# A change to a kernel

A Trainium2 kernel in raw Bass. Each change is traced through the code before it is run; then its result is given, and at the end why.

## The inputs

From the reference program:

~~~python
D_MODEL = 1024
BATCH = 1
SEQ = 256
DEPTH = 1
ROPE_THETA = 10000.0
NORM_EPS = 1e-6
Q_BLOCK = 128
MLA_HEADS = 8
MLA_NOPE_DIM = 64
MLA_ROPE_DIM = 32
MLA_QK_DIM = MLA_NOPE_DIM + MLA_ROPE_DIM
MLA_V_DIM = 64
MLA_Q_LORA = 768
MLA_KV_LORA = 256
MLA_WIDTH = MLA_HEADS * MLA_V_DIM
DIFF_HEADS = 4
DIFF_HEAD_DIM = 64
DIFF_V_DIM = 2 * DIFF_HEAD_DIM
DIFF_WIDTH = DIFF_HEADS * DIFF_V_DIM
N_BRANCHES = 2
IN_WIDTH = MLA_Q_LORA + MLA_KV_LORA + MLA_ROPE_DIM + 3 * DIFF_WIDTH + N_BRANCHES * D_MODEL
N_EXPERTS = 32
TOP_K = 4
D_EXPERT = D_MODEL
SWIGLU_ALPHA = 1.702
SWIGLU_LIMIT = 7.0
kernel_name = 'hybrid_mla_diffattn_gated_moe'
~~~

The reference program's inputs, by name, type and shape:

~~~text
x: float32 [1, 256, 1024]
attn_norm: float32 [1, 1024]
w_in: float32 [1, 1024, 4640]
mla_q_lat_norm: float32 [1, 768]
mla_kv_lat_norm: float32 [1, 256]
mla_w_uq: float32 [1, 768, 768]
mla_w_ukv: float32 [1, 256, 1024]
mla_q_norm: float32 [1, 96]
mla_k_norm: float32 [1, 96]
diff_q_norm: float32 [1, 64]
diff_k_norm: float32 [1, 64]
diff_lambda_q1: float32 [1, 64]
diff_lambda_k1: float32 [1, 64]
diff_lambda_q2: float32 [1, 64]
diff_lambda_k2: float32 [1, 64]
diff_subln: float32 [1, 128]
w_branch_mla: float32 [1, 512, 1024]
w_branch_diff: float32 [1, 512, 1024]
w_out: float32 [1, 1024, 1024]
ffn_norm: float32 [1, 1024]
w_router: float32 [1, 1024, 32]
b_router: float32 [1, 32]
w_mlp1: float32 [1, 32, 1024, 2048]
b_mlp1: float32 [1, 32, 2048]
w_mlp2: float32 [1, 32, 1024, 1024]
b_mlp2: float32 [1, 32, 1024]
~~~

## The kernel

This version passes the check below. Parts that the changes do not touch are left out, as marked.

~~~python
import math
from contextlib import ExitStack
import numpy as np
import concourse.bass as bass
from concourse import mybir
F32 = mybir.dt.float32
F32R = mybir.dt.float32r
I32 = mybir.dt.int32
ALU = mybir.AluOpType
ACT = mybir.ActivationFunctionType
AX = mybir.AxisListType
P = 128
SEQ, D = 256, 1024
NM = SEQ // P
KD = D // P
# ... lines 16 to 18 left out
Q_LORA, KV_LORA = 768, 256
KQ, KKV = Q_LORA // P, KV_LORA // P
# ... lines 21 to 24 left out
E, TOP_K, F = 32, 4, D
# ... lines 26 to 28 left out
PAIRS = E // 2
JOBS = ROUNDS * PAIRS
COLS = ROUNDS * E + 2
O_Q, O_KV = 0, Q_LORA
# ... lines 33 to 35 left out
HALF = 512
RING, SLOT = 12, 2048
HEAD_RING = 8
BUFFERS = RING - 1 - HEAD_RING
HEAD_HOMES, HI_HOMES = (0, 1, 2, 3, 6, 7, 8, 9), (4, 5, 10)
DOUBLE, QUAD = 2 * SLOT, 4 * SLOT
EXTRA = 2
WIDE = RING // 2 + EXTRA
QUADS = WIDE // 2
# ... lines 45 to 51 stand in the diff
FRONT, LAST = FRONT_PAIRS * JOB_CHUNKS, (PAIRS - FRONT_PAIRS) // 2
assert CYCLE % WIDE == 0 and max(ONCE) < FRONT - WIDE and FRONT_PAIRS + 2 * LAST + 1 == PAIRS
BIG = 1e30
QKA_ORDER = (0, 4, 1, 5, 2, 6, 3, 7)
# ... lines 56 to 70 left out
HEAD = head_chunks()
NHEAD = len(HEAD)
FREE_AT = NHEAD - 6, NHEAD - 4, NHEAD - 3, NHEAD - 2, NHEAD, NHEAD
HALF_FREE = {3: NHEAD - 5, 4: NHEAD - 4, 5: NHEAD - 3, 6: NHEAD - 1}
SPLIT = [n for n, c in enumerate(HEAD) if c[0] not in ("w_uq", "w_ukv")]
# ... lines 76 to 101 left out
HEAD_AT = [P * sum(nk * cols for _, _, nk, _, cols in HEAD[:n]) for n in range(NHEAD)]
def chunk_index(matrix, k, c0):
    return next(n for n, (w, k0, nk, c, _) in enumerate(HEAD) if (w, c) == (matrix, c0) and k0 <= k < k0 + nk)
def build(nc, x, x_turned, g_turned, q_lat_norm, kv_lat_norm, b1, b2, head_w, expert_q, rows, out):
    ctx = ExitStack()
    with ctx:
        def sb(name, cols, dt=F32, parts=P):
            return ctx.enter_context(nc.sbuf_tensor(name, [parts, cols], dt))
        sems = {}
        def sem(name):
            if name not in sems:
                sems[name] = ctx.enter_context(nc.semaphore(name))
            return sems[name]
        with nc.sbuf_tensor("ring_s", [P, RING * SLOT], F32R) as ring_s, \
             nc.sbuf_tensor("feat_s", [P, KD * SEQ], F32R) as feat_s, \
# ... lines 117 to 123 left out
        tok_r = sb("tok_r", NM * D)
# ... lines 125 to 138 left out
        v3 = lambda t, a: t.rearrange("p (a b) -> p a b", a=a)
        acc = v3(acc_r[:], NM)
        xn, xT_raw = v3(tok_r[:], NM), v3(tok_r[:], KD)
        featT = v3(feat_s[:], KD), v3(ring_s[:, (RING - 1) * SLOT:RING * SLOT], KD)
# ... lines 143 to 169 left out
        y_sb = late_r[:, DOUBLE:DOUBLE + D]
        fold = sb("fold", E)
        ident, before, ones = sb("ident", P), sb("before", P), sb("ones", P)
# ... lines 173 to 193 left out
        bank = [ctx.enter_context(nc.psum_tensor(f"bank{i}", [P, HALF], F32)) for i in range(8)]
        landed = [sem(f"landed{s}") for s in range(WIDE + len(ONCE))]
        head_landed = [sem(f"head_landed{s}") for s in range(HEAD_RING)]
        ring_used = sem("ring_used")
        extra = [pool_r[:, 0:DOUBLE], pool_r[:, DOUBLE:2 * DOUBLE]]
        once = [gate_r[:], qkT_r[:], late_r[:, 0:DOUBLE]]
        def head_slot(n, cols=SLOT):
            s = HEAD_HOMES[n % HEAD_RING]
            return ring[:, s * SLOT:s * SLOT + cols]
# ... lines 203 to 207 left out
        def split_views(n):
            _, _, nk, _, cols = HEAD[n]
            lo = HEAD_HOMES[n % HEAD_RING] * SLOT
            lo = ring_s[:, lo:lo + nk * cols]
            if n == NHEAD - 2:
                return tok_s[:, 0:nk * cols], lo
            hi = HI_HOMES[(n if n < NHEAD - 2 else n - 2) % BUFFERS] * SLOT
            return ring_s[:, hi:hi + nk * cols], lo
# ... lines 216 to 218 left out
        def load_expert_chunk(eng, n, c, pair):
            half = slice(c % 2 * DOUBLE, (c % 2 + 1) * DOUBLE)
            eng.dma_start(slot(n), expert_q[pair, c // 2, :, half]).then_inc(landed[slot_of(n)], 16)
# ... lines 222 to 225 left out
        tab_v = tab.rearrange("p (m c) -> p m c", m=NM)
        rope_d = qkT_r[:, 3 * D:3 * D + HALF].rearrange("p (m h j c) -> p m h j c", m=NM, h=2, j=4)
        rope_a = qkT_r[:, 3 * D + HALF:3 * D + HALF + HALF // 2].rearrange("p (m h j c) -> p m h j c", m=NM, h=2, j=4)
        nope_gain = qkT_r[:, 3 * D + HALF + HALF // 2:3 * D + HALF + HALF // 2 + NOPE]
# ... lines 230 to 246 stand in the diff
                if n == 6:
                    sp.dma_start(g_qlat, gain(q_lat_norm, Q_LORA)).then_inc(sem("lat_gain_landed"), 16)
                    sp.dma_start(g_kvlat, gain(kv_lat_norm, KV_LORA)).then_inc(sem("lat_gain_landed"), 16)
                if n == 7:
# ... lines 251 to 257 stand in the diff
                part = slice(c % 2 * DOUBLE + a * SLOT, c % 2 * DOUBLE + (a + 1) * SLOT)
                sp.dma_start(slot(n)[:, a * SLOT:(a + 1) * SLOT], expert_q[pair, c // 2, :, part])\
                  .then_inc(landed[slot_of(n)], 16)
            firsts = [n for n in range(NHEAD, NHEAD + FRONT) if n - NHEAD not in ONCE]
            firsts.insert(0, firsts.pop(WIDE - 1))
            for n in firsts:
                place, s_ = ring_place(n), slot_of(n)
                if place >= WIDE:
                    before_n = next(i for i in range(NHEAD, n) if i - NHEAD not in ONCE and ring_place(i) == place - WIDE)
                    if n in HALVED:
                        sp.wait_ge(sem("half_used"), place - WIDE + 1)
                        load_half(n, 0)
                    sp.wait_ge(ring_used, before_n + 1)
                elif s_ == 0:
                    sp.wait_ge(sem("valued"), HD + HA)
                elif s_ == 1:
                    sp.wait_ge(sem("qka_turned"), HA)
                    sp.wait_ge(sem("o_turned"), 4)
                else:
                    if n in HALVED:
                        sp.wait_ge(ring_used, HALF_FREE[s_])
                        load_half(n, 0)
                    sp.wait_ge(ring_used, FREE_AT[s_ - EXTRA])
# ... lines 281 to 284 left out
            def load_pair(i, pair, cycle):
                for c in range(0, JOB_CHUNKS, 2):
                    at = (i * JOB_CHUNKS + c) // 2
                    sp.wait_ge(ring_used, CYCLE * cycle + NHEAD + FRONT + 2 * at + 1 - WIDE + 1)
                    sp.dma_start(quad(at), expert_q[pair, c // 2]).then_inc(landed[quad_slot(at)], 16)
# ... lines 290 to 294 left out
            for c in range(PIECES[0][0]):
                sp.wait_ge(ring_used, NHEAD + FRONT + CYCLE * LAST + c - WIDE + 1)
                half = slice(c % 2 * DOUBLE, (c % 2 + 1) * DOUBLE)
                sp.dma_start(end_home(c), expert_q[PAIRS - 1, c // 2, :, half]).then_inc(landed[end_slot(c)], 16)
            for q, (c, k, nk) in enumerate(PIECES):
                if k == 0:
                    sp.wait_ge(ring_used, NHEAD + FRONT + CYCLE * LAST + c - WIDE + 1)
# ... lines 302 to 304 left out
            sp.wait_ge(sem("counted"), 1)
            most = sp.value_load(fullest_i[0:1, 0:1], min_val=0, max_val=SEQ)
            for i in range(2 * NM):
                m, c = i % 2, slice((i // 2) * HALF, (i // 2 + 1) * HALF)
                sp.wait_ge(sem("acc_added"), 4 * (PAIRS - 1) + i + 1)
                sp.dma_start(out[m * P:(m + 1) * P, c], acc[:, m, c]).then_inc(sem("stored"), 16)
            sp.wait_ge(sem("stored"), 16 * 2 * NM)
            with sp.If(most > SLOTS):
                for c in range(PIECES[0][0], JOB_CHUNKS, 2):
                    sp.sem_inc(landed[end_slot(c)], 16)
                with sp.Fori(1, ROUNDS) as r:
                    with sp.If(most > r * SLOTS):
                        with sp.Fori(0, PAIRS // 2) as j:
                            load_pair(1, 2 * j, r * (PAIRS // 2) + j - (FRONT_PAIRS + 1) // 2)
                            load_pair(0, 2 * j + 1, r * (PAIRS // 2) + j - FRONT_PAIRS // 2)
                        sp.wait_ge(sem("rounds_added"), r)
                        for m in range(NM):
                            sp.dma_start(out[m * P:(m + 1) * P, :], acc[:, m]).then_inc(sem("stored"), 16)
                        sp.wait_ge(sem("stored"), 16 * 2 * NM + 16 * NM * r)
# ... lines 324 to 332 stand in the diff
            pool.memset(weight[:], 0.0).then_inc(sem("const_set"), 1)
            pool.memset(fold[:], 0.0).then_inc(sem("const_set"), 1)
            pool.wait_ge(sem("const_set"), 8)
            pool.affine_select(out=ident[:], in_=ident[:], compare_op=ALU.not_equal, fill=1.0, base=0,
                               pattern=[[-1, P]], channel_multiplier=1).then_inc(sem("ident_ready"), 1)
# ... lines 338 to 342 left out
            for q in range(4):
                pool.affine_select(out=fold[:], in_=fold[:], compare_op=ALU.not_equal, fill=1.0, base=-E * q,
                                   pattern=[[-1, E]], channel_multiplier=1).then_inc(sem("const_set"), 1)
                pool.wait_ge(sem("const_set"), 9 + q)
# ... lines 347 to 378 left out
            for m in range(NM):
# ... lines 380 to 383 left out
                pool.tensor_tensor(t4[:, :, NOPE:NOPE + quarter], a, b, ALU.subtract).then_inc(sem("qka_scaled"), 1)
                pool.tensor_tensor(t4[:, :, NOPE + quarter:], c, d, ALU.add).then_inc(sem("qka_scaled"), 1)
# ... lines 386 to 409 left out
        def _(pe):
            def turn(dst, src, rows=P):
                return pe.transpose(dst, src, ident[0:rows, 0:rows])
            def split_part(banks, n, ks, ms=range(NM)):
                name, k0, nk, _, cols = HEAD[n]
# ... lines 415 to 421 stand in the diff
                        for left, right in ((0, hi), (0, lo), (1, hi)):
                            mm = pe.matmul(banks[m][:, 0:cols], featT[left][:, first + k, m * P:(m + 1) * P], right[:, k - k0, :],
                                           start=(k == 0 and left == 0 and right is hi),
                                           stop=(k == kmax - 1 and left == 1), skip_group_check=True)
                if ks[-1] == k0 + nk - 1 and ms[-1] == NM - 1:
                    mm.then_inc(ring_used, 1)
                elif ks[-1] == kmax - 1 and (name, HEAD[n][3]) == ("w_out", HALF):
                    mm.then_inc(sem("h_first"), 1)
# ... lines 430 to 438 stand in the diff
                return bank[2 * (u % 4)], bank[2 * (u % 4) + 1]
# ... lines 440 to 449 stand in the diff
                b = unit(4 + m)
                pe.wait_ge(sem("lat_ready"), 2 * (m + 1))
                for k in range(KQ + KKV):
                    src = qlat[:, m, k * P:(k + 1) * P] if k < KQ else kvlat[:, m, (k - KQ) * P:(k - KQ + 1) * P]
                    mm = turn(b[k // 4][:, (k % 4) * P:(k % 4 + 1) * P], src)
# ... lines 455 to 460 left out
            def up_part(b, n, k, first, m, c, at, ends):
                hi, lo = (v3(v, HEAD[n][2]) for v in split_views(n))
                for left, right in ((0, hi), (0, lo), (1, hi)):
                    mm = pe.matmul(b, latT[left][:, k, m * P:(m + 1) * P], right[:, at, c],
                                   start=(first and left == 0 and right is hi), stop=(ends and left == 1),
                                   skip_group_check=True)
                return mm
            for i, n in enumerate(UP[:-1]):
# ... lines 469 to 473 left out
                mm.then_inc(ring_used, 1)
# ... lines 475 to 480 left out
            mm.then_inc(ring_used, 1)
# ... lines 482 to 488 left out
            def diff_scores(i):
                if i:
                    pe.wait_ge(sem("scored"), 2 * i)
                for m in range(NM):
                    for a in range(2):
                        half = slice(a * DD, (a + 1) * DD)
                        mm = pe.matmul(bank[a][:, m * P:(2 * m + 1) * P], dqkT[half, i, m * P:(m + 1) * P],
                                       dqkT[half, SUB // 2 + i, 0:(m + 1) * P], start=(m == 0), stop=True,
                                       skip_group_check=True)
                        if m == NM - 1:
                            mm.then_inc(sem("scores"), 1)
            def scores(s):
                pe.wait_ge(sem("scored"), s - 1)
                for m in range(NM):
                    q = qkaT[0:QK_A, s - SUB, m * P:(m + 1) * P]
                    k = qkaT[0:QK_A, HA + s - SUB, 0:(m + 1) * P]
                    mm = pe.matmul(bank[s % 2][:, m * P:(2 * m + 1) * P], q, k, start=(m == 0), stop=True,
                                   skip_group_check=True)
# ... lines 507 to 652 left out
            def logits(m):
                pe.wait_ge(sem("partial_copied"), m + 1)
                pe.matmul(bank[5][:, m * E:(m + 1) * E], partial[:, m * P:(m + 1) * P], fold[:],
                          start=True, stop=True, skip_group_check=True).then_inc(sem("logits"), 1)
# ... lines 657 to 665 left out
            def start_u(f, j, start=True):
                pe.wait_ge(sem("pick_ready"), j + 1)
                for g in range(2):
                    q = slice((2 * g + f) * E, (2 * g + f + 1) * E)
                    pe.matmul(bank[2 * f + g][:], pick[q].rearrange("p e s -> p (e s)"), b1_sb[q, :],
                              start=start, stop=False, skip_group_check=True)
            split_part((bank[2], bank[3]), n + 2, range(KD // 2), (0,))
            split_part((bank[2], bank[3]), n + 3, range(KD // 2, KD - 2), (0,))
            split_part((bank[2], bank[3]), n + 3, range(KD - 2, KD), (0,))
# ... lines 675 to 681 stand in the diff
                    for left, right in ((0, hi), (0, lo), (1, hi)):
                        mm = pe.matmul(bank[1 if a else 3][:, 0:HALF // 2], featT[left][:, k, P:], right[:, k - HEAD[chunk][1], cols],
                                       start=(k == 0 and left == 0 and right is hi), stop=(k == KD - 1 and left == 1),
                                       skip_group_check=True)
# ... lines 686 to 688 left out
            mm.then_inc(ring_used, 1)
# ... lines 690 to 695 left out
            part_logits(1, slice(0, P)).then_inc(sem("partials"), 1)
# ... lines 697 to 701 left out
            last_quarter(n + 3, range(KD - 2, KD), 1).then_inc(ring_used, 1)
# ... lines 703 to 714 left out
            part_logits(1, slice(P, SEQ)).then_inc(sem("partials"), 1)
# ... lines 716 to 727 left out
            def count_tokens():
                for m in range(NM):
                    mm = pe.matmul(bank[3][:, 0:E], ones[:], chosen_v[:, m], start=(m == 0), stop=(m == 1),
                                   skip_group_check=True)
# ... lines 732 to 745 left out
            def pair_arrive(i, cycle, c, end=False):
# ... lines 747 to 754 left out
                elif c % 2 == 0:
                    laps = JOB_CHUNKS // QUADS
                    pe.wait_ge(landed[quad_slot(at)], 16 * laps * cycle + 16 * quad_lap(at))
                return quad(at)[:, c % 2 * DOUBLE:(c % 2 + 1) * DOUBLE]
            def turn_act(half):
# ... lines 760 to 770 stand in the diff
                            pe.matmul(bank[2 * h + m][:, a * HALF // 2:(a + 1) * HALF // 2], weightT[e, m * P:(m + 1) * P],
                                      part[e, :], start=(a == 0), stop=False, skip_group_check=True)
                    pe.matmul(bank[2 * h + m][:], gatedT[:, m * P:(m + 1) * P], y_sb[:, h * HALF:(h + 1) * HALF],
                              start=not second, stop=True, skip_group_check=True).then_inc(sem("scattered"), 1)
            def pair(i, cycle, first=False, second=False, ahead=True, end=False):
                j = i if cycle is None else FRONT_PAIRS + 2 * cycle + i
                begun = [(c, k) for c, k, _ in PIECES]
                if not ahead and not end:
# ... lines 779 to 781 left out
                    pe.wait_ge(sem("acc_added"), 4 * j - 2)
                    start_u(0, j)
                for f in range(2):
                    if f == 1:
                        if not first:
                            pe.wait_ge(sem("acc_added"), 4 * j)
                            start_u(1, j)
                    for k in range(KD):
                        if first and f == 0:
                            if k in (1, 4):
                                first_gather(1, range(4, 6) if k == 1 else range(6, KD))
                            if k in (0, 2, 6):
                                pe.wait_ge(sem("xT_copied"), (0, 2, 6).index(k) + 1)
# ... lines 795 to 800 left out
                        for g, b in enumerate((bank[2 * f], bank[2 * f + 1])):
                            for e in range(2):
                                mm = pe.matmul(b[e * SLOTS:(e + 1) * SLOTS, :], xT[:, k, e * SLOTS:(e + 1) * SLOTS],
                                               w[:, e, g, :], start=(late and k == 0), stop=(k == KD - 1),
                                               skip_group_check=True)
                        if k % 2:
                            mm.then_inc(ring_used, 1)
# ... lines 808 to 815 left out
                for c in range(4):
# ... lines 817 to 821 left out
                    for q in range(4):
                        k = 4 * (c % 2) + q
                        if end and (8 + c, q) in begun:
                            pe.wait_ge(sem(f"piece_landed{begun.index((8 + c, q))}"), 16)
# ... lines 826 to 829 left out
                        if c == 2 and q == (1 if end else 3):
                            if q == 3:
                                mm.then_inc(ring_used, 1)
                            pe.wait_ge(sem("gatedT_copied"), j + 1)
                            if ahead:
# ... lines 835 to 841 stand in the diff
                        pe.wait_ge(sem("act_ready1"), j + 1)
                        turn_act(1)
                        pe.wait_ge(sem("gated_ready"), j + 1)
                        for m in range(NM):
                            mm = turn(bank[2][:, m * P:(m + 1) * P], gated[:, m].rearrange("p e s -> p (e s)"))
# ... lines 847 to 851 left out
                        if ahead:
                            pe.wait_ge(sem("onehot_ready"), j + 2)
                            gather(0)
                if ahead:
                    pe.wait_ge(sem("acc_added"), 4 * j + 2)
# ... lines 857 to 862 stand in the diff
                pair(i, None, second=(i == FRONT_PAIRS - 1))
            with pe.Fori(0, LAST) as j:
                pair(0, j)
                pair(1, j)
            pair(0, LAST, ahead=False, end=True)
# ... lines 868 to 875 left out
        def _(act):
            act.dma_start(g_col[:], g_turned).then_inc(sem("gain_landed"), 16)
            def x_hi(k):
                act.activation(featT[0][:, k], xT_raw[:, k], ACT.Copy, scale=g_col[:, k:k + 1]).then_inc(sem("x_hi"), 1)
# ... lines 880 to 883 left out
            def chunk_hi(n, halves=1):
                if n:
                    act.wait_ge(head_landed[n % HEAD_RING], 16 * (n // HEAD_RING + 1))
                if n == NHEAD - 2:
                    act.wait_ge(sem("merged_turned"), 2 * NM)
                elif n >= BUFFERS:
                    act.wait_ge(ring_used, (n if n < NHEAD - 2 else n - 2 + BUFFERS) - BUFFERS + 1)
                _, _, nk, _, cols = HEAD[n]
                for a in range(halves):
                    c = slice(a * nk * cols // halves, (a + 1) * nk * cols // halves)
                    ins = act.copy(split_views(n)[0][:, c], head_slot(n, nk * cols)[:, c])
                    if a == halves - 1:
                        ins.then_inc(sem("hi_ready"), 1)
                    else:
                        ins.then_inc(sem("first_hi"), 1)
            def split_hi(i, halves=1):
                chunk_hi(SPLIT[i], halves)
            act.wait_ge(sem("const_set"), 8)
# ... lines 902 to 919 stand in the diff
            split_hi(4)
            act.wait_ge(sem("x_squared"), NM)
            act.activation(ssq[:, 0:NM], ssq[:, 0:NM], ACT.Sqrt, bias=eps[:], scale=1.0 / D).then_inc(sem("x_norm_steps"), 1)
            act.wait_ge(sem("x_norm_steps"), 2)
# ... lines 924 to 926 left out
            for u, c0 in enumerate((O_Q, O_Q + Q_LORA // 2, O_KV)):
                if u:
                    split_hi(2 * u + 3)
                act.wait_ge(ring_used, chunk_index("w_in", 4, c0) + 1)
# ... lines 931 to 944 left out
            act.activation(ssq[:, 4:6], ssq[:, 4:6], ACT.Sqrt, bias=eps[:], scale=1.0 / Q_LORA).then_inc(sem("lat_rooted"), 1)
# ... lines 946 to 956 left out
            act.wait_ge(ring_used, chunk_index("w_in", 4, O_DQ) + 1)
# ... lines 958 to 970 left out
            act.wait_ge(ring_used, chunk_index("w_in", 4, O_DK) + 1)
# ... lines 972 to 979 left out
            act.wait_ge(ring_used, chunk_index("w_uq", 4, 0) + 1)
# ... lines 981 to 986 left out
            act.wait_ge(ring_used, chunk_index("w_ukv", 0, 0) + 1)
            for i in range(2):
                for m in range(NM):
                    b = bank[2 * ((9 + i) % 4) + m][:].rearrange("p (h d) -> p h d", h=4)
                    act.copy(qka[:, m, HA + 4 * i:HA + 4 * i + 4, 0:NOPE], b[:, :, 0:NOPE]).then_inc(sem("k_copied"), 1)
                    act.copy(va[:, m, 4 * i:4 * i + 4, :], b[:, :, NOPE:]).then_inc(sem("unit_copied"), 1)
# ... lines 993 to 1013 left out
            def oT_copy(i):
                act.wait_ge(sem("o_turned"), i + 1)
                act.wait_ge(ring_used, chunk_index("w_bd", 0, 0) - (1 if i < 2 else 0))
                k = 4 * (i // 2)
                act.copy(featT[0][:, k:k + 4, (i % 2) * P:(i % 2 + 1) * P], v3(bank[i][:], 4)).then_inc(sem("featT_hi"), 1)
# ... lines 1019 to 1059 left out
            for p_ in range(0, HA, 2):
                i = QKA_ORDER[p_]
                act.wait_ge(sem("qka_turned"), p_ + 1)
                act.copy(qkaT[0:QK_A, 2 * i:2 * i + 2, :], v3(bank[p_][0:QK_A, :], 2)).then_inc(sem("qkaT_copied0"), 1)
# ... lines 1064 to 1066 left out
            for s in range(SUB, HEADS + 1):
# ... lines 1068 to 1074 left out
                if s == HEADS:
                    probsT_copy(t - 1)
                    act.wait_ge(ring_used, chunk_index("w_bd", 0, 0))
# ... lines 1078 to 1119 left out
            def tT_copy(i):
                h, m = i // 2, i % 2
                act.wait_ge(sem("t_turned"), i + 1)
                if i == 1:
                    act.wait_ge(ring_used, chunk_index("w_out", 0, HALF) + 1)
                act.copy(tT[:, 4 * h:4 * h + 4, m * P:(m + 1) * P], v3(bank[4 + i][:], 4)).then_inc(sem("tT_copied"), 1)
            def last_tT_copy(a):
# ... lines 1127 to 1129 left out
                else:
                    act.wait_ge(ring_used, chunk_index("w_out", 4, HALF) + 1)
                act.copy(tT[:, 4 + 2 * a:6 + 2 * a, P:], v3(bank[7 - a][:, 0:HALF // 2], 2)).then_inc(sem("tT_copied"), 1)
# ... lines 1133 to 1143 left out
            def h_root(m):
                act.wait_ge(sem("h_squared"), 3 + 2 * m)
                act.wait_ge(sem("h_biased"), 1 + m)
                act.activation(ssq[:, 54 + m:55 + m], ssq[:, 52 + m:53 + m], ACT.Sqrt, bias=ssq[:, 56 + m:57 + m],
                               scale=1.0 / D).then_inc(sem("h_rooted"), 1)
            def t_scale(m):
# ... lines 1150 to 1152 left out
                act.activation(t_sb[:, m], acc[:, m], ACT.Copy, scale=rstd[:, 54 + m:55 + m]).then_inc(sem("t_scaled"), 1)
# ... lines 1154 to 1163 left out
            last_tT_copy(1)
            last_square(1)
            h_root(1)
            t_scale(1)
            for m in range(NM):
                act.wait_ge(sem("top_negated"), m + 1)
                act.activation(expd_v[:, m], logit_v[:, m, 0:E], ACT.Exp, bias=negtop[:, m:m + 1]).then_inc(sem("router_exped"), 1)
            def pair(j, first=False, second=False):
                for f in range(2):
                    act.wait_ge(sem(f"glu_ready{f}"), j + 1)
                    act.activation(sig, glu, ACT.Sigmoid, scale=ALPHA).then_inc(sem(f"sig_ready{f}"), 1)
                    act.wait_ge(sem(f"act_turned{f}"), j + 1)
                    act.wait_ge(ring_used, JOB_CHUNKS * j + NHEAD)
                    act.copy(aT[f], v3(bank[6 + f][:], 4)).then_inc(sem(f"aT_copied{f}"), 1)
                act.wait_ge(sem("gated_turned"), j + 1)
                if not first:
                    act.wait_ge(sem("scattered"), 4 * j)
                if second:
                    act.wait_ge(sem("weightT_steps"), 1)
                act.copy(gatedT, bank[2][:, 0:SEQ]).then_inc(sem("gatedT_copied"), 1)
                if second:
                    act.copy(weightT[:], bank[2][0:2 * E, SEQ:]).then_inc(sem("weightT_steps"), 1)
                act.wait_ge(ring_used, JOB_CHUNKS * j + NHEAD + 10)
                act.copy(y_sb[:, 0:HALF], bank[4][:]).then_inc(sem("y_copied0"), 1)
            pair(0, first=True)
            with act.Fori(1, FRONT_PAIRS - 1) as j:
                pair(j)
            pair(FRONT_PAIRS - 1, second=True)
            with act.Fori(FRONT_PAIRS, PAIRS) as j:
                pair(j)
            act.wait_ge(sem("counted"), 1)
            most = act.value_load(fullest_i[0:1, 0:1], min_val=0, max_val=SEQ)
            with act.If(most > SLOTS):
                with act.Fori(1, ROUNDS) as r:
                    with act.If(most > r * SLOTS):
                        with act.Fori(0, PAIRS) as p_:
                            pair(r * PAIRS + p_)
        @block.vector
        def _(dve):
# ... lines 1203 to 1206 left out
                dve.wait_ge(sem("dve_chain"), chain[0])
            tt, ts, stt = dve.tensor_tensor, dve.tensor_scalar, dve.scalar_tensor_tensor
            dve.memset(logit_v[:, :, E:], -SENTINEL).then_inc(sem("sentinels"), 1)
            def split_lo(i, halves=(0, 1)):
# ... lines 1211 to 1220 stand in the diff
            def turned_lo(i, k, m, b, before):
                dve.wait_ge(sem("featT_hi"), before + i + 1)
                c = slice(m * P, (m + 1) * P)
                tt(featT[1][:, k:k + 4, c], v3(bank[b][:], 4), featT[0][:, k:k + 4, c], ALU.subtract)\
                    .then_inc(sem("featT_ready"), 1)
            def x_lo(k):
# ... lines 1227 to 1241 stand in the diff
                split_lo(i)
            dve.wait_ge(sem("small_landed"), 16)
            link(tt(scratch_m[:, 0:2 * DD], lam_in[:, 0:2 * DD], lam_in[:, 2 * DD:], ALU.mult))
            dve.tensor_reduce(lam[:, 0:2], v3(scratch_m[:, 0:2 * DD], 2), AX.X, ALU.add).then_inc(sem("lambda_steps"), 1)
# ... lines 1246 to 1249 left out
                stt(qlat[:, m], qlat[:, m], rstd[:, 4 + m:5 + m], g_qlat, ALU.mult, ALU.mult).then_inc(sem("lat_ready"), 1)
                stt(kvlat[:, m, 0:KV_LORA], kvlat[:, m, 0:KV_LORA], rstd[:, 6 + m:7 + m], g_kvlat, ALU.mult, ALU.mult)\
                    .then_inc(sem("lat_ready"), 1)
            def up_lo(i):
# ... lines 1254 to 1260 stand in the diff
                c = slice(m * P, (m + 1) * P)
                tt(latT[1][:, 4 * i:4 * i + 4, c], v3(bank[2 * m + i][:], 4), latT[0][:, 4 * i:4 * i + 4, c],
                   ALU.subtract).then_inc(sem("latT_ready"), 1)
            def qkd_sum(h, m):
# ... lines 1265 to 1268 left out
            def qkd_rotate(h, m):
# ... lines 1270 to 1282 left out
                tt(x1, a, b, ALU.subtract).then_inc(sem("qkd_ready"), 1)
                tt(x2, c, d, ALU.add).then_inc(sem("qkd_ready"), 1)
# ... lines 1285 to 1307 left out
            def scale_mask(s):
# ... lines 1309 to 1313 left out
                stt(scored[:, s % 4], bank[s % 2][:, 0:3 * P], scale, mask, ALU.mult, ALU.add).then_inc(sem("scored"), 1)
# ... lines 1315 to 1319 left out
            def combine(i):
# ... lines 1321 to 1326 left out
                for m in range(NM):
                    c = slice(0, P) if m == 0 else slice(P, 3 * P)
                    stt(one[:, c], two[:, c], by[:, m:m + 1], one[:, c], ALU.mult, ALU.add).then_inc(sem("combined"), 1)
# ... lines 1330 to 1402 left out
            def gate(name, h, g0, b0):
                dve.wait_ge(ring_used, chunk_index(name, 0, h * HALF) + 1)
                for m in range(NM):
                    g = gates[:, m, g0 + h * HALF:g0 + (h + 1) * HALF]
                    tt(g, bank[b0 + m][:], g, ALU.mult).then_inc(sem("branch_gated"), 1)
# ... lines 1408 to 1429 left out
            def h_add(h, m):
                c = slice(h * HALF, (h + 1) * HALF)
                tt(acc[:, m, c], bank[2 * h + m][:], acc[:, m, c], ALU.add).then_inc(sem("h_ready"), 1)
            dve.wait_ge(ring_used, chunk_index("w_out", 4, 0) + 1)
# ... lines 1434 to 1438 left out
            ts(ssq[:, 56:58], ssq[:, 50:52], 1.0 / D, EPS, ALU.mult, ALU.add).then_inc(sem("h_biased"), 1)
# ... lines 1440 to 1449 left out
            def choose(m):
# ... lines 1451 to 1453 left out
                stt(logit_v[:, m, 0:E], bank[5][:, m * E:(m + 1) * E], rstd[:, 54 + m:55 + m], b_rt,
                    ALU.mult, ALU.add).then_inc(sem("logits_read"), 1)
# ... lines 1456 to 1480 left out
            for a in range(2):
# ... lines 1482 to 1484 left out
                else:
                    dve.wait_ge(ring_used, chunk_index("w_out", 4, HALF) + 1)
                tt(acc[:, 1, c], bank[1 if a else 3][:, 0:HALF // 2], acc[:, 1, c], ALU.add).then_inc(sem("h_ready"), 1)
            dve.wait_ge(sem("h_squared"), 4)
            stt(ssq[:, 57:58], ssq[:, 60:61], 1.0 / D, ssq[:, 57:58], ALU.mult, ALU.add).then_inc(sem("h_biased"), 1)
# ... lines 1490 to 1504 left out
                ts(weight_v[:, m, 0:E], expd_v[:, m], grec[:, m:m + 1], None, ALU.mult).then_inc(sem("weights_ready"), 1)
            def onehots(j):
                for m in range(NM):
                    ins = tt(onehot[:, m], iota_b, spread(place_v[:, m, bass.ds(2 * j, 2)]), ALU.is_equal)
# ... lines 1509 to 1515 stand in the diff
                if first:
                    dve.wait_ge(sem("weights_ready"), NM)
                else:
                    dve.wait_ge(sem("gated_turned"), j)
                for m in range(NM):
                    ins = tt(gated[:, m], onehot[:, m], spread(weight_v[:, m, bass.ds(2 * j, 2)]), ALU.mult)
                ins.then_inc(sem("gated_ready"), 1)
                dve.wait_ge(sem("gathered"), 2 * j + 3)
                dve.wait_ge(sem("gated_ready"), j + 1)
                onehots(j + 1).then_inc(sem("onehot_ready"), 1)
                for f in range(2):
                    dve.wait_ge(ring_used, JOB_CHUNKS * j + NHEAD + KD // 2 * (f + 1))
                    if f == 1:
                        dve.wait_ge(sem("act_turned0"), j + 1)
                    elif not first:
                        dve.wait_ge(sem("act_turned1"), j)
                    ts(glu, bank[2 * f][:], LIMIT, None, ALU.min).then_inc(sem(f"glu_ready{f}"), 1)
                    ts(lin, bank[2 * f + 1][:], LIMIT, -LIMIT, ALU.min, ALU.max).then_inc(sem(f"lin_ready{f}"), 1)
                    dve.wait_ge(sem(f"glu_ready{f}"), j + 1)
                    dve.wait_ge(sem(f"lin_ready{f}"), 2 * j + 1)
                    stt(lin, lin, 1.0, glu, ALU.add, ALU.mult).then_inc(sem(f"lin_ready{f}"), 1)
                    dve.wait_ge(sem(f"lin_ready{f}"), 2 * j + 2)
                    dve.wait_ge(sem(f"sig_ready{f}"), j + 1)
                    tt(act_out, lin, sig, ALU.mult).then_inc(sem(f"act_ready{f}"), 1)
                picks(j + 1).then_inc(sem("pick_ready"), 1)
                if first:
                    dve.wait_ge(sem("counts"), 1)
                    link(dve.tensor_reduce(fullest[:, 0:1], bank[3][:, 0:E], AX.X, ALU.max))
# ... lines 1544 to 1557 stand in the diff
                for r in range(1, ROUNDS):
                    ts(place_v[:, m, r * E:(r + 1) * E], place_v[:, m, 0:E], -float(SLOTS * r), None, ALU.add)\
                        .then_inc(sem("placed"), 1)
                    dve.tensor_copy(weight_v[:, m, r * E:(r + 1) * E], weight_v[:, m, 0:E]).then_inc(sem("placed"), 1)
# ... lines 1562 to 1568 stand in the diff
                with dve.Fori(1, ROUNDS) as r:
                    with dve.If(most > r * SLOTS):
                        dve.wait_ge(sem("stored"), 16 * 2 * NM + 16 * NM * (r - 1))
                        dve.sem_inc(sem("round_steps"), 1)
                        with dve.Fori(0, PAIRS) as p_:
                            pair(r * PAIRS + p_, ahead=False, again=True)
                        dve.wait_ge(sem("acc_added"), 4 * PAIRS * (r + 1))
# ... lines 1576 to 1578 left out
def rope_tables():
    cols = []
# ... lines 1581 to 1588 left out
    for name, k0, nk, c0, cols in HEAD:
# ... lines 1590 to 1596 left out
    both = np.concatenate([up, down], axis=1)
# ... lines 1598 to 1626 left out
~~~

## The check

Each version is built for the chip and then run in the instruction-level simulator with its race detector on. The run must end, and the outputs must be finite and agree with the reference within bounds. A version can fail by a data race, a semaphore race, a deadlock, NaN or inf, wrong values, a read of memory that it has not written, or a refusal by the build. The simulator fills memory that was never written with NaN and refuses most reads of bytes that still belong to an earlier tile. The race detector takes semaphore waits and drains, with what follows from them, as order. Queue order serves between TensorE's matmuls and transposes, except in the row-tile case below; on another engine it does not order a compute instruction's write after an earlier compute instruction's read, whatever the distance. It also counts as data races, when nothing orders them, two engines on one PSUM bank and 32-partition quadrant, reads included; two matmuls from different row tiles of one tiling mode into one bank and quadrant; and two Pool instructions in which different Q7 cores both read or both write the same 16 partitions, the cores being counted from each operand's start partition. A wait on an engine's compute instruction covers its earlier compute instructions. Most reads of SBUF or PSUM bytes last written under another tensor's name are refused, padding included.

## Change 1, to the kernel above

~~~diff
--- before.py
+++ after.py
@@ -45,7 +45,7 @@
 ONCE = (33, 42, 51)
 FRONT_PAIRS = 5
 PIECES = tuple((c, k, 2) for c in range(8, 11) for k in (0, 2)) + ((11, 0, 2), (11, 2, 1), (11, 3, 1))
-WARM = 30
+WARM = 11
 FIRST_PARTS, FIRST_BANKS = (range(2), range(2, 6), range(6, KD)), (6, 7, 5)
 JOB_CHUNKS = 3 * KD // 2
 CYCLE = 2 * JOB_CHUNKS
@@ -230,17 +230,18 @@
         block = ctx.enter_context(nc.Block())
         @block.sync
         def _(sp):
-            HALF_K = KD // 2 * SEQ
             for n, (_, _, nk, _, cols) in enumerate(HEAD):
-                if n == 0:
-                    src = head_w[0:P * nk * cols].rearrange("(p n) -> p n", p=P)
+                src = head_w[HEAD_AT[n]:HEAD_AT[n] + P * nk * cols].rearrange("(p n) -> p n", p=P)
+                if n < 2:
                     for q in range(2):
-                        c = slice(q * HALF_K // 2, (q + 1) * HALF_K // 2)
-                        sp.dma_start(tok_r[:, c], x_turned[:, c]).then_inc(sem(f"xT_landed{q}"), 16)
-                        c = slice(q * nk * cols // 2, (q + 1) * nk * cols // 2)
-                        sp.dma_start(head_slot(0, nk * cols)[:, c], src[:, c])\
-                          .then_inc(head_landed[0] if q else sem("first_landed"), 16)
-                    sp.dma_start(tok_r[:, HALF_K:], x_turned[:, HALF_K:]).then_inc(sem("xT_landed2"), 16)
+                        c = slice(q * 2 * SEQ, (q + 1) * 2 * SEQ)
+                        if n == 0:
+                            sp.dma_start(tok_r[:, c], x_turned[:, c]).then_inc(sem(f"xT_landed{q}"), 16)
+                        c = slice(q * 2 * cols, (q + 1) * 2 * cols)
+                        sp.dma_start(head_slot(n, nk * cols)[:, c], src[:, c])\
+                          .then_inc(head_landed[n] if q else sem(f"first_landed{n}"), 16)
+                    if n == 0:
+                        sp.dma_start(tok_r[:, 4 * SEQ:], x_turned[:, 4 * SEQ:]).then_inc(sem("xT_landed2"), 16)
                     continue
                 if 4 <= n < 4 + NM:
                     sp.dma_start(acc[:, n - 4], x[(n - 4) * P:(n - 3) * P, :]).then_inc(sem(f"x_landed{n - 4}"), 16)
@@ -251,7 +252,6 @@
                     sp.dma_start(rows_sb[:], rows).then_inc(sem("small_landed"), 16)
                 if n >= HEAD_RING:
                     sp.wait_ge(ring_used, n - HEAD_RING + 1)
-                src = head_w[HEAD_AT[n]:HEAD_AT[n] + P * nk * cols].rearrange("(p n) -> p n", p=P)
                 sp.dma_start(head_slot(n, nk * cols), src).then_inc(head_landed[n % HEAD_RING], 16)
             def load_half(n, a):
                 pair, c = (n - NHEAD) // JOB_CHUNKS, (n - NHEAD) % JOB_CHUNKS
@@ -324,9 +324,9 @@
                         sp.sem_inc(sem("round_steps"), 1)
         @block.gpsimd
         def _(pool):
+            pool.memset(ones[:], 1.0).then_inc(sem("const_set"), 1)
             pool.memset(ident[:], 0.0).then_inc(sem("const_set"), 1)
             pool.memset(before[:], 1.0).then_inc(sem("const_set"), 1)
-            pool.memset(ones[:], 1.0).then_inc(sem("const_set"), 1)
             pool.memset(mask, 0.0).then_inc(sem("const_set"), 1)
             pool.memset(eye[:], 0.0).then_inc(sem("const_set"), 1)
             pool.memset(eps[:], EPS).then_inc(sem("const_set"), 1)
@@ -415,7 +415,7 @@
                 i = SPLIT.index(n)
                 first = 4 if name == "w_ba" else 0
                 kmax = KD if name in ("w_in", "w_out") else 4
-                pe.wait_ge(sem("lo_ready"), 2 * i + (2 if ks[-1] >= k0 + nk // 2 else 1))
+                pe.wait_ge(sem("lo_ready"), 2 * i - (0 if ks[-1] >= k0 + nk // 2 else 1))
                 hi, lo = (v3(v, nk) for v in split_views(n))
                 for m in ms:
                     for k in ks:
@@ -430,9 +430,9 @@
             def split_product(banks, chunks):
                 for n in chunks:
                     split_part(banks, n, range(HEAD[n][1], HEAD[n][1] + HEAD[n][2]))
-            pe.wait_ge(sem("ident_ready"), 1)
+            pe.wait_ge(sem("const_set"), 1)
             for i in range(WARM):
-                turn(bank[7][:, 0:P], ident[:])
+                pe.matmul(bank[7][:, 0:P], ones[:], ones[:], start=True, stop=True, skip_group_check=True)
             def unit(u):
                 if u >= 4:
                     pe.wait_ge(sem("unit_copied"), 2 * (u - 3))
@@ -440,10 +440,31 @@
             def project(u, c0):
                 i = chunk_index("w_in", 0, c0)
                 split_product(unit(u), (i, i + 1))
-            for k in range(KD):
-                pe.wait_ge(sem("x_lo"), k + 1)
-                split_part(unit(0), 2 * k // KD, (k,))
-            project(1, O_Q + Q_LORA // 2)
+            def first_part(n, ks, hi_sem, hi_count, lo_sem, lo_count):
+                banks, cols = unit(0), HEAD[n][4]
+                hi, lo = (v3(v, HEAD[n][2]) for v in split_views(n))
+                pe.wait_ge(sem("x_hi"), ks[-1] + 1)
+                pe.wait_ge(sem(hi_sem), hi_count)
+                for left, right in ((0, hi), (1, hi), (0, lo)):
+                    if left == 1:
+                        pe.wait_ge(sem("x_lo"), ks[-1] + 1)
+                    elif right is lo:
+                        pe.wait_ge(sem(lo_sem), lo_count)
+                    for k in ks:
+                        for m in range(NM):
+                            mm = pe.matmul(banks[m][:, 0:cols], featT[left][:, k, m * P:(m + 1) * P],
+                                           right[:, k - HEAD[n][1], :], start=(k == 0 and left == 0 and right is hi),
+                                           stop=(k == KD - 1 and right is lo), skip_group_check=True)
+                return mm
+            for k in range(KD // 2):
+                mm = first_part(0, (k,), "first_hi", k + 1, "first_split", k + 1)
+            mm.then_inc(ring_used, 1)
+            first_part(1, (4, 5), "first_hi", KD // 2 + 1, "lo_ready", 1)
+            first_part(1, (6, 7), "hi_ready", 1, "lo_ready", 2).then_inc(ring_used, 1)
+            pe.wait_ge(sem("ident_ready"), 1)
+            for k in range(0, KD // 2, 2):
+                split_part(unit(1), 2, (k, k + 1))
+            split_product(unit(1), (3,))
             project(2, O_KV)
             project(3, O_DQ)
             for m in range(NM):
@@ -675,7 +696,7 @@
             h_turn(0, 0)
             h_turn(0, 1)
             def last_quarter(chunk, ks, a):
-                pe.wait_ge(sem("lo_ready"), 2 * SPLIT.index(chunk) + 2)
+                pe.wait_ge(sem("lo_ready"), 2 * SPLIT.index(chunk))
                 hi, lo = (v3(v, HEAD[chunk][2]) for v in split_views(chunk))
                 cols = slice(a * HALF // 2, (a + 1) * HALF // 2)
                 for k in ks:
@@ -760,11 +781,11 @@
                 for c in range(4):
                     mm = turn(bank[6 + half][:, c * P:(c + 1) * P], act_out[:, c * P:(c + 1) * P])
                 mm.then_inc(sem(f"act_turned{half}"), 1)
-            def scatter(h, j, second):
+            def scatter(h, j, second, ms=range(NM)):
                 pe.wait_ge(sem(f"y_copied{h}"), j + 1)
                 if second:
                     pe.wait_ge(sem("b2_landed"), 32)
-                for m in range(NM):
+                for m in ms:
                     if second:
                         e = slice(h * E, (h + 1) * E)
                         for a, part in enumerate(b2_sb):
@@ -835,7 +856,7 @@
                                 pe.wait_ge(sem("xT_copied"), 2 * j + 5)
                             if second:
                                 pe.wait_ge(sem("weightT_steps"), 2)
-                            scatter(0, j, second)
+                            scatter(0, j, second, (0,) if end else range(NM))
                     if c != 2 or end:
                         mm.then_inc(ring_used, 1)
                     if c == 0:
@@ -857,6 +878,8 @@
                     start_u(0, j + 1)
                 if first:
                     pe.wait_ge(sem("counted"), 1)
+                if end:
+                    scatter(0, j, second, (1,))
                 scatter(1, j, second)
             pair(0, None, first=True)
             for i in range(1, FRONT_PAIRS):
@@ -902,18 +925,30 @@
             act.activation(ssq[:, 63:64], eps[:], ACT.Copy)
             act.wait_ge(sem("gain_landed"), 16)
             hi, raw = split_views(0)[0], head_slot(0, HEAD[0][2] * HEAD[0][4])
+            def first_hi(k):
+                c = slice(k * HEAD[0][4], (k + 1) * HEAD[0][4])
+                act.copy(hi[:, c], raw[:, c]).then_inc(sem("first_hi"), 1)
+            def second_hi(q):
+                c = slice(q * 2 * HEAD[1][4], (q + 1) * 2 * HEAD[1][4])
+                act.copy(split_views(1)[0][:, c], head_slot(1, HEAD[1][2] * HEAD[1][4])[:, c])\
+                   .then_inc(sem("hi_ready" if q else "first_hi"), 1)
             for q in range(2):
                 act.wait_ge(sem(f"xT_landed{q}"), 16)
                 x_hi(2 * q)
                 x_hi(2 * q + 1)
-                act.wait_ge(head_landed[0] if q else sem("first_landed"), 16)
-                c = slice(q * HEAD[0][4] * 2, (q + 1) * HEAD[0][4] * 2)
-                act.copy(hi[:, c], raw[:, c]).then_inc(sem("hi_ready" if q else "first_hi"), 1)
+                act.wait_ge(head_landed[0] if q else sem("first_landed0"), 16)
+                first_hi(2 * q)
+                first_hi(2 * q + 1)
             act.wait_ge(sem("xT_landed2"), 16)
-            for k in range(KD // 2, KD):
-                x_hi(k)
-            split_hi(1, 2)
-            split_hi(2)
+            x_hi(4)
+            x_hi(5)
+            act.wait_ge(sem("first_landed1"), 16)
+            second_hi(0)
+            x_hi(6)
+            x_hi(7)
+            act.wait_ge(head_landed[1], 16)
+            second_hi(1)
+            split_hi(2, 2)
             split_hi(3)
             x_square(0)
             x_square(1)
@@ -1211,10 +1246,10 @@
                 n = SPLIT[i]
                 _, _, nk, _, cols = HEAD[n]
                 hi, lo = split_views(n)
-                if i in (0, 1, 27) and halves == (0,):
-                    dve.wait_ge(sem("first_hi"), (0, 1, 27).index(i) + 1)
+                if i in (1, 2, 27) and halves == (0,):
+                    dve.wait_ge(sem("first_hi"), (1, 2, 27).index(i) + KD // 2 + 1)
                 else:
-                    dve.wait_ge(sem("hi_ready"), n + 1)
+                    dve.wait_ge(sem("hi_ready"), n)
                 for a in halves:
                     c = slice(a * nk * cols // 2, (a + 1) * nk * cols // 2)
                     tt(lo[:, c], head_slot(n, nk * cols)[:, c], hi[:, c], ALU.subtract).then_inc(sem("lo_ready"), 1)
@@ -1227,15 +1262,23 @@
                 dve.wait_ge(sem("x_hi"), k + 1)
                 stt(featT[1][:, k], xT_raw[:, k], g_col[:, k:k + 1], featT[0][:, k], ALU.mult, ALU.subtract)\
                     .then_inc(sem("x_lo"), 1)
+            def first_lo(k):
+                hi, lo = split_views(0)
+                c = slice(k * HEAD[0][4], (k + 1) * HEAD[0][4])
+                dve.wait_ge(sem("first_hi"), k + 1)
+                tt(lo[:, c], head_slot(0, HEAD[0][2] * HEAD[0][4])[:, c], hi[:, c], ALU.subtract).then_inc(sem("first_split"), 1)
             for q in range(2):
                 x_lo(2 * q)
                 x_lo(2 * q + 1)
-                split_lo(0, (q,))
-            for k in range(KD // 2, KD):
-                x_lo(k)
-            split_lo(1, (0,))
-            split_lo(1, (1,))
-            for i in range(2, 9):
+                first_lo(2 * q)
+                first_lo(2 * q + 1)
+            for q in range(2):
+                x_lo(KD // 2 + 2 * q)
+                x_lo(KD // 2 + 2 * q + 1)
+                split_lo(1, (q,))
+            split_lo(2, (0,))
+            split_lo(2, (1,))
+            for i in range(3, 9):
                 if i == 5:
                     dve.wait_ge(sem("x_norm_steps"), 1)
                     dve.reciprocal(rstd[:, 0:NM], ssq[:, 0:NM]).then_inc(sem("x_norm_steps"), 1)
@@ -1254,7 +1297,7 @@
                 n = UP[i]
                 _, _, nk, _, cols = HEAD[n]
                 hi, lo = split_views(n)
-                dve.wait_ge(sem("hi_ready"), n + 1)
+                dve.wait_ge(sem("hi_ready"), n)
                 tt(lo, head_slot(n, nk * cols), hi, ALU.subtract).then_inc(sem("up_ready"), 1)
             def latT_lo(m, i):
                 dve.wait_ge(sem("unit_copied"), 9 + 2 * m + i)
@@ -1509,7 +1552,7 @@
                 return ins
             def picks(j):
                 return dve.tensor_copy(pick, spread(eye[:, bass.ds(2 * j, 2)]))
-            def pair(j, first=False, ahead=True, again=False):
+            def pair(j, first=False, ahead=True, again=False, end=False):
                 if again:
                     xT_copy(j, 6)
                 dve.wait_ge(sem("onehot_ready"), j + 1)
@@ -1544,14 +1587,14 @@
                     dve.tensor_copy(fullest_i[:], fullest[:, 0:1]).then_inc(sem("counted"), 1)
                 if ahead:
                     xT_copy(j + 1, 0)
-                for h in range(2):
-                    if h == 1:
+                for i in range(2 * NM):
+                    h, m = i // NM, i % NM
+                    if i == (1 if end else 2):
                         dve.wait_ge(ring_used, JOB_CHUNKS * j + NHEAD + JOB_CHUNKS)
                         dve.tensor_copy(y_sb[:, HALF:], bank[5][:]).then_inc(sem("y_copied1"), 1)
-                    for m in range(NM):
-                        dve.wait_ge(sem("scattered"), 4 * j + 2 * h + m + 1)
-                        a = acc[:, m, h * HALF:(h + 1) * HALF]
-                        tt(a, bank[2 * h + m][:], a, ALU.add).then_inc(sem("acc_added"), 1)
+                    dve.wait_ge(sem("scattered"), 4 * j + i + 1)
+                    a = acc[:, m, h * HALF:(h + 1) * HALF]
+                    tt(a, bank[i][:], a, ALU.add).then_inc(sem("acc_added"), 1)
             pair(0, first=True)
             dve.memset(place_v[:, :, ROUNDS * E:], 0.0).then_inc(sem("placed"), 1)
             for m in range(NM):
@@ -1562,7 +1605,7 @@
             dve.wait_ge(sem("placed"), NM + 2 * NM * (ROUNDS - 1) + 1)
             with dve.Fori(1, PAIRS - 1) as j:
                 pair(j)
-            pair(PAIRS - 1, ahead=False)
+            pair(PAIRS - 1, ahead=False, end=True)
             dve.wait_ge(sem("acc_added"), 4 * PAIRS)
             most = dve.value_load(fullest_i[0:1, 0:1], min_val=0, max_val=SEQ)
             with dve.If(most > SLOTS):
~~~

### Trace

1. Hunks in order.
 - `WARM` goes from 30 to 11.
 - SP: chunks 0 and 1 load in halves, on `first_landed0`, `first_landed1`, `head_landed[0]` and `head_landed[1]`; `src` is hoisted.
 - Pool: the `ones` memset moves first.
 - PE: the `lo_ready` count drops by 2; warm-up becomes matmuls of `ones` into bank 7; `first_part` covers chunks 0 and 1 in banks 0 and 1; `last_quarter` is recounted.
 - PE tail: `scatter` takes `ms`; the end pair defers (h=0, m=1).
 - ACT: chunk 0 is split in four pieces on `first_hi`, chunk 1 in two, chunk 2 in two.
 - DVE: `first_lo` on `first_split`; `split_lo` and `up_lo` recounted; the final add loop is reshaped with `end`.

2. SP loads. Is every byte still loaded once? Chunk 0 has four k rows, since the old `2 * k // KD` mapped k 0..3 to chunk 0. With cols = 384 it is 1536 wide, and halves `q * 2 * cols` give 0..768 and 768..1536. Chunk 1 is the same from `HEAD_AT[1]`. `x_turned` moves as 0..512, 512..1024 and 1024 on, which is the whole 2048. Besides the whole-chunk load, the `continue` skips only the n = 4.., 6, 7 and `n >= HEAD_RING` branches, none of which holds for n = 1. `head_landed[0]` and `head_landed[1]` get 16 each, so chunk 8's wait at 32 keeps its meaning. Each half has its own semaphore, as the Trainium skill asks of DMAs in flight together. Closed.

3. `first_hi` and `hi_ready`. ACT posts `first_hi` 1..4 for chunk 0, 5 for chunk 1's first half, then `hi_ready` 1 for its second. `split_hi(2, 2)` posts `first_hi` 6 and `hi_ready` 2; `split_hi(3)` posts 3. So chunk n is done at `hi_ready` n, and `split_lo` and `up_lo` now wait for n. The half waits are `(1, 2, 27).index(i) + KD // 2 + 1` = 5, 6, 7. The call that posts 7 is in left-out lines; formerly it was the third post, and the four of chunk 0 and one each of chunks 1 and 2 precede it, so 7 fits. All come from one FIFO engine, so a count names one instruction.

4. In-place split. Can DVE overwrite raw bytes that ACT still reads? `first_lo(k)` waits `first_hi` k+1, and ACT's later copies read other columns. `split_lo(1, (0,))` waits 5 and `split_lo(1, (1,))` waits `hi_ready` 1, each after the copy of that half. DVE's raw read follows the DMA through ACT's wait on `first_landed0`, `head_landed[0]`, `first_landed1` or `head_landed[1]`. `hi` lies in homes 4, 5 and 10 for chunks 0, 1 and 2, and chunk 3 waits `ring_used` 1. Ordered.

5. `lo_ready`. Chunk 0 now posts `first_split` 1..4. Chunk 1 posts `lo_ready` 1 and 2, chunk 2 posts 3 and 4, chunk 3 posts 5 and 6, so chunk i gives 2i-1 and 2i. `split_part` waits 2i-1 or 2i; for chunk 2 with ks (0, 1), 1 < 2 gives 3, and (2, 3) gives 4. `last_quarter` waits 2i. The DVE loop starts at 3, so chunk 2 is not split twice. Any `lo_ready` wait in left-out lines cannot be judged.

6. `first_part`. For k = 0 it waits `x_hi` 1, `first_hi` 1, then `x_lo` 1, then `first_split` 1. `start` is set at k = 0 on (0, hi) for m = 0 in bank 0 and m = 1 in bank 1, the first matmul of each bank. For k = 7, `right is lo` is the last product, and `stop` falls there. For ks (4, 5) the waits are `x_hi` 6, `first_hi` 5, `x_lo` 6, `lo_ready` 1; for (6, 7) they are 8, `hi_ready` 1, 8, 2. The same three products are summed for every k and m, so values agree up to order. `ring_used` is 1 after chunk 0's last matmul and 2 after chunk 1's; chunk 2's (2, 3) and chunk 3 post 3 and 4. ACT's read of banks 0 and 1 still waits for chunk 1.

7. Can the three queues block one another at the start? ACT runs x_hi 0, 1, first_hi 0, 1, x_hi 2, 3, first_hi 2, 3, x_hi 4, 5, half, 6, 7, half without waiting on DVE or PE. DVE runs x_lo 0, 1, first_lo 0, 1 and so on in the same order. PE's waits follow. `split_hi(3)` waits `ring_used` 1, which needs only chunk 0. No cycle.

8. Warm-up. Are the `ones` bytes written before PE reads them? `const_set` has eight Pool memsets; the first is now `ones`, so a wait for 1 names it. Counted: ones, ident, before, mask, eye, eps, weight, fold = 8, which matches ACT's and Pool's wait for 8. `ones` is already an fp32 stationary operand in `count_tokens`, and here it is moving too, 128 columns into one bank. The later writer of bank 7, unit 3, is PE in queue order. The first transpose comes after `ident_ready`, still waited before chunk 2.

9. End pair on PE. `scatter(0, j, second, (0,))` posts `scattered` 4j+1; after c = 3 come (0, 1), then h = 1, posting 4j+2 to 4j+4. `mm` in the c loop is not touched by `scatter`, so `ring_used` still reaches 12 in the pair. j is 5 + 2·LAST = 15, and DVE passes `end` at PAIRS - 1 = 15.

10. End pair on DVE. i = 0 waits `scattered` 4j+1 and adds bank 0. At i = 1 it waits `ring_used` +12, copies bank 5, posts `y_copied1`, then waits 4j+2. Could that wait close a cycle? PE reaches the twelfth `ring_used` with no wait on the deferred add, since `acc_added` 4j+2 is waited only `if ahead`. PE's `scatter(1)` wants `y_copied1`, already due. While DVE reads bank 0, PE writes bank 5 or 1; while it reads bank 5, PE writes bank 1; `y_sb` halves are disjoint. Bank 1's earlier DVE read precedes `gated`-side waits as for the old m = 1 write, only later now.

11. Other pairs: `i == 2` puts the copy after the h = 0 adds, and `bank[i]` equals `bank[2 * h + m]`. The output order of `acc_added` against SP's m = i % 2, c = i // 2 is kept.

12. Weighing. Two names more on the semaphore list is small. The riskiest new access is DVE's in-place `tt(lo[:, c], ...)` on chunk 0, closed by `dve.wait_ge(sem("first_hi"), k + 1)`. Every renumbered count agrees in the printed lines; what remains is an unrenumbered wait in left-out lines. The forecast is a pass.

Verdict before the run: it passes the check (chance of passing: 90 in 100).

### Result

The version passed the check. It also gave the right result on a Trainium2 chip.

## Why change 1 passed

A near version failed with a data race:

~~~text
PsumBankConflict: PSUM bank conflict (core 0): Activation READ(bank5) and the earlier DVE READ(bank5) both use PSUM bank 5, partitions 0-31, and nothing orders them: the earlier instruction is DVE instruction #606 and engine Activation is only synchronized with DVE instructions through #603.
Prior Instruction I-4916 : DVE TensorCopy wait:S[ring_used]>=224 out=[dt.float32@late_r_set+4864:[[5632, 128], [1, 256]]] in=[dt.float32@bank5_set+256:[[512, 128], [1, 256]]]  update:S[y_copied1]++1
Current Instruction I-4134 : ACT TensorCopy wait:S[ring_used]>=224 out=[dt.float32@late_r_set+4608:[[5632, 128], [1, 256]]] in=[dt.float32@bank5_set:[[512, 128], [1, 256]]]  update:S[y_end]++1
~~~

From that version to this one:

~~~diff
--- before.py
+++ after.py
@@ -881,5 +881,4 @@
                 if end:
                     scatter(0, j, second, (1,))
-                    pe.wait_ge(sem("y_end"), 1)
                 scatter(1, j, second)
             pair(0, None, first=True)
@@ -1205,5 +1204,5 @@
                 act.wait_ge(sem("top_negated"), m + 1)
                 act.activation(expd_v[:, m], logit_v[:, m, 0:E], ACT.Exp, bias=negtop[:, m:m + 1]).then_inc(sem("router_exped"), 1)
-            def pair(j, first=False, second=False, end=False):
+            def pair(j, first=False, second=False):
                 for f in range(2):
                     act.wait_ge(sem(f"glu_ready{f}"), j + 1)
@@ -1222,14 +1221,10 @@
                 act.wait_ge(ring_used, JOB_CHUNKS * j + NHEAD + 10)
                 act.copy(y_sb[:, 0:HALF], bank[4][:]).then_inc(sem("y_copied0"), 1)
-                if end:
-                    act.wait_ge(ring_used, JOB_CHUNKS * j + NHEAD + JOB_CHUNKS)
-                    act.copy(y_sb[:, HALF:HALF + HALF // 2], bank[5][:, 0:HALF // 2]).then_inc(sem("y_end"), 1)
             pair(0, first=True)
             with act.Fori(1, FRONT_PAIRS - 1) as j:
                 pair(j)
             pair(FRONT_PAIRS - 1, second=True)
-            with act.Fori(FRONT_PAIRS, PAIRS - 1) as j:
+            with act.Fori(FRONT_PAIRS, PAIRS) as j:
                 pair(j)
-            pair(PAIRS - 1, end=True)
             act.wait_ge(sem("counted"), 1)
             most = act.value_load(fullest_i[0:1, 0:1], min_val=0, max_val=SEQ)
@@ -1596,7 +1591,6 @@
                     h, m = i // NM, i % NM
                     if i == (1 if end else 2):
-                        c = slice(HALF + HALF // 2 if end else HALF, D)
                         dve.wait_ge(ring_used, JOB_CHUNKS * j + NHEAD + JOB_CHUNKS)
-                        dve.tensor_copy(y_sb[:, c], bank[5][:, c.start - HALF:]).then_inc(sem("y_copied1"), 1)
+                        dve.tensor_copy(y_sb[:, HALF:], bank[5][:]).then_inc(sem("y_copied1"), 1)
                     dve.wait_ge(sem("scattered"), 4 * j + i + 1)
                     a = acc[:, m, h * HALF:(h + 1) * HALF]
~~~

The likeliest place to break was the last pair's tail, where the drain of bank 5 moves up to `if i == (1 if end else 2):`. The line that keeps it right is `dve.tensor_copy(y_sb[:, HALF:], bank[5][:]).then_inc(sem("y_copied1"), 1)`: one engine reads the whole bank. ACT's copy there is `act.copy(y_sb[:, 0:HALF], bank[4][:])`, another bank.

The near version split this drain. ACT copied `bank[5][:, 0:HALF // 2]` and DVE the other 256 columns. Both waited for the same `JOB_CHUNKS * j + NHEAD + JOB_CHUNKS`, which the message shows as `ring_used` >= 224. One count releases both and orders neither. The message names this pair: I-4916 reads `bank5_set+256`, I-4134 reads `bank5_set`, and ACT is synchronized only through DVE #603 while the read is #606.

The deciding rule comes from the check's text and the message: two engines on one PSUM bank and 32-partition quadrant conflict, reads included. Disjoint columns do not help. The Trainium skill's PSUM page says the same of the chip, where ACT and DVE reads of one bank and quadrant raise `PSUM_COLLISION`; no chip run of the near version is shown.

At the head, the renumbered counts hold: chunk 0 posts `first_split`, so chunk i posts `lo_ready` 2i-1 and 2i, as the new waits ask.

The trace in hindsight. The forecast was right. Steps 3, 5, 9 and 10 decided it: the recounted waits and the tail order.

Step 10 followed the bank 5 copy and the cycle through `y_copied1`, but did not ask whether a second engine reads bank 5, the fault of the near version. Step 12 named the chunk 0 split as the riskiest access instead; its closing line does hold.

Step 3 rested on a left-out call for `first_hi` 7, and step 5 left unseen `lo_ready` waits open. The pass settles both for the simulated run, and the chip's right result supports it.

To carry over. When a PSUM drain is moved or shared between ACT and DVE, list every engine that reads that bank and find a wait between them. A common producer count and disjoint columns do not order two readers.
